# A change to a kernel

A Trainium2 kernel in raw Bass. Each change is traced through the code before it is run; then its result is given, and at the end why.

## The inputs

From the reference program:

~~~python
D_MODEL = 1024
BATCH = 1
SEQ = 512
DEPTH = 2
CHUNK = 64
N_MEM = 256
N_MIXERS = 4
EPS = 1e-6
ROPE_THETA = 10000.0
A_EXPAND = 128
A_HEADS = D_MODEL // A_EXPAND
A_KDIM = A_EXPAND
A_VDIM = D_MODEL // A_HEADS
A_WIDTH = A_HEADS * A_KDIM
B_KERNEL = 31
B_WIDTH = D_MODEL
C_HEAD_DIM = 64
C_Q_HEADS = D_MODEL // C_HEAD_DIM
C_GROUP = 8
C_KV_HEADS = C_Q_HEADS // C_GROUP
C_WINDOW = 128
C_WINDOW_CHUNKS = C_WINDOW // CHUNK
C_Q_WIDTH = C_Q_HEADS * C_HEAD_DIM
C_KV_WIDTH = C_KV_HEADS * C_HEAD_DIM
D_HEAD_DIM = 64
D_HEADS = D_MODEL // D_HEAD_DIM
D_WIDTH = D_HEADS * D_HEAD_DIM
D_QBLOCK = 128
X_HEADS = 4
X_HEAD_DIM = 128
X_WIDTH = X_HEADS * X_HEAD_DIM
MIX_WIDTH = D_MODEL
OUT_IN = MIX_WIDTH + X_WIDTH
A_IN = 4 * A_WIDTH + X_WIDTH
B_IN = 2 * B_WIDTH + X_WIDTH
C_IN = C_Q_WIDTH + 2 * C_KV_WIDTH + X_WIDTH
D_IN = 3 * D_WIDTH + D_HEADS + X_WIDTH
FFN_HIDDEN = -(-8 * D_MODEL // (3 * 256)) * 256
kernel_name = "hybrid_interleaved_streaming_trunk"
~~~

The reference program's inputs, by name, type and shape:

~~~text
x: float32 [1, 512, 1024]
mem: float32 [1, 256, 1024]
positions: int32 [1, 512]
norm_mix_g: float32 [2, 1024]
norm_ffn_g: float32 [2, 1024]
w_out: float32 [2, 1536, 1024]
xattn_w_kv: float32 [2, 1024, 1024]
ffn_w_gu: float32 [2, 1024, 5632]
ffn_w_down: float32 [2, 2816, 1024]
mem_norm_g: float32 [1024]
final_norm_g: float32 [1024]
a_w_in: float32 [1, 1024, 4608]
a_b_in: float32 [1, 4608]
a_lb_table: float32 [3, 1024]
a_onorm_g: float32 [1, 128]
b_w_in: float32 [1, 1024, 2560]
b_b_in: float32 [1, 2560]
b_dw_w: float32 [1, 31, 1024]
b_dw_b: float32 [1, 1024]
b_ln_g: float32 [1, 1024]
b_ln_b: float32 [1, 1024]
c_w_in: float32 [0, 1024, 1792]
c_b_in: float32 [0, 1792]
c_sinks: float32 [0, 16]
d_w_in: float32 [0, 1024, 3600]
d_b_in: float32 [0, 3600]
~~~

## The kernel

This version passes the check below. Parts that the changes do not touch are left out, as marked.

~~~python
from contextlib import ExitStack
import concourse.bass as bass
from concourse import mybir
F32 = mybir.dt.float32
F32R = mybir.dt.float32r
U32 = mybir.dt.uint32
ALU = mybir.AluOpType
ACT = mybir.ActivationFunctionType
AX_X = mybir.AxisListType.X
P = 128
EPS = 1e-6
CHUNK = 1024
def trunk(nc, x, mem, g_mix, g_ffn, w_out, w_kv, w_gu, w_down, g_mem, g_fin,
          a_w, a_b, a_lb, a_on, b_w, b_b, b_dw, b_dwb, b_lng, b_lnb, out):
    S, D = x.shape[1], x.shape[2]
    M = mem.shape[1]
    KT = D // P
    ST = S // P
    MT = M // P
    XH = 4
    XW = XH * P
    NH = D // P
# ... lines 23 to 34 left out
    rounds, pos = [], 0
    for r in range(KT):
# ... lines 37 to 42 stand in the diff
             ("mix1", pos), ("out1", MIXT), ("gu1", 2 * FT), ("down1", FT)]
    first, NCH = {}, 0
# ... lines 45 to 56 left out
    vec_rows, col, at = [], {}, 0
# ... lines 58 to 66 left out
    at = 0
# ... lines 68 to 81 left out
    with ExitStack() as ctx:
        where = [nc.sbuf_base + (-nc.sbuf_base) % 64]
        def place(name, shape, dt=F32, at=None):
            size = 4
            for n in shape[1:]:
                size *= n
            at = at and at + (-at) % 32
            if at is None:
                at = where[0]
                where[0] += size + (-size) % 32
            return nc.alloc_sbuf_tensor_at(name, shape, dt, offset=at)
        def sem(name):
# ... lines 94 to 99 stand in the diff
        hc = place("hc", [P, 2, 6])
        small = place("small", [P, 128])
        xT = place("xT", [P, KT, S])
        at_xg = where[0]
# ... lines 104 to 109 left out
        msq = place("msq", [P, S])
        sqsum = place("sqsum", [P, S])
        sq = place("sq", [P, 2, S])
        xgt = place("xgt", [P, 2, S])
        evt = place("evt", [P, 2, S])
        at_kv = where[0]
# ... lines 116 to 120 left out
        arena = where[0]
# ... lines 122 to 125 left out
        at_val = where[0]
        val = place("val", [P, ST, D])
        at_heads = where[0]
# ... lines 129 to 132 left out
        at_tail = where[0]
        tb = place("tb", [P, S])
        vh = place("vh", [P, 2, ST, P])
# ... lines 136 to 138 left out
        att = place("att", [P, ST, S], at=at_kv)
        vbias = place("vbias", [P, D], at=at_tail)
        xq = place("xq", [P, XH, S], at=at_heads)
        prob = place("prob", [P, ST, M], at=at_heads + 4 * XH * S)
        probT = place("probT", [P, MT, S], at=at_heads + 4 * XH * S + 4 * ST * M)
        memH = place("memH", [P, KT, M], F32R, at=arena)
        memL = place("memL", [P, KT, M], F32R, at=arena + 4 * KT * M)
        mrow = place("mrow", [P, MT, D], at=arena + 8 * KT * M)
        xrow = place("xrow", [P, ST, D], at=arena + 8 * KT * M + 4 * MT * D)
        vrow = place("vrow", [P, 4, P], at=arena + 8 * KT * M + 4 * MT * D + 4 * ST * D)
        msc = place("msc", [P, MT, D], at=at_val)
        y = place("y", [P, KT, S], at=at_val)
        PU = PAD + S + 2
        upad = place("upad", [P, PU], at=at_tail)
        upH = place("upH", [P, PU], F32R, at=at_tail + 4 * PU)
        upL = place("upL", [P, PU], F32R, at=at_tail + 8 * PU)
# ... lines 155 to 160 stand in the diff
        dgL = place("dgL", [P, 2, NTE, P], F32R, at=at_mixL + 8 * NTE * P)
        dwh = place("dwh", [P, TAPS * KT], F32R, at=at_tail + 12 * PU + 8 * S)
        dwl = place("dwl", [P, TAPS * KT])
        orow = place("orow", [P, ST, D], at=at_val)
        yT = place("yT", [P, KT, S], at=at_xg)
        assert max(where[0], arena + 8 * FT * S) <= nc.sbuf_usable_end, (where, nc.sbuf_usable_end)
        ps = ctx.enter_context(nc.psum_tensor("ps", [P, 8, 512], F32))
# ... lines 168 to 184 left out
        stat_done = sem("stat_done")
        ms_ready = sem("ms_ready")
# ... lines 187 to 192 stand in the diff
        hc_ready = sem("hc_ready")
        h_act = sem("h_act")
# ... lines 195 to 202 left out
        act_step, act_lo = sem("act_step"), sem("act_lo")
        c_sig, c_u, c_uhi, c_ulo, c_tap, c_y = (sem("c_sig"), sem("c_u"), sem("c_uhi"), sem("c_ulo"), sem("c_tap"),
# ... lines 205 to 215 stand in the diff
            return base + i * k, base // 2 + i * (k // 2), base % 2
        @block.sync
        def _(sp):
# ... lines 219 to 230 left out
            for c in range(2 * XH):
# ... lines 232 to 236 left out
                if n == 1:
                    for t in range(ST):
                        sp.dma_start(xrow[:, t, :], x[0, t * P:(t + 1) * P, :]).then_inc(s_x, 16)
                    sp.dma_start(vbias[:, :], a_b[0:1, 2 * D:3 * D].partition_broadcast(P)[:, 0, :]).then_inc(s_vb, 16)
            for layer in range(2):
                if layer == 0:
                    n = first["xq0"]
                    for c in range(XH):
                        fetch((n + c, c % 2), columns(a_w[0], 4 * D + c * P), P)
                    n = first["val"]
                    for c in range(2 * GT):
                        fetch((n + c, c % 2), rows(a_w[0], 2 * (c % GT), 2 * D + 512 * (c // GT)), 512)
# ... lines 249 to 285 left out
            sp.wait_ge(s_out, 16 * ST)
        @block.gpsimd
        def _(pool):
            step = [0]
            def link(ins):
                step[0] += 1
                ins.then_inc(s_pool, 1)
                pool.wait_ge(s_pool, step[0])
# ... lines 294 to 296 left out
            nc.gpsimd.memset(ones[:, :], 1.0).then_inc(s_const, 1)
            link(nc.gpsimd.memset(mask[:, :, :], 0.0))
            link(nc.gpsimd.tensor_copy(mask[:, 0, :], ident[:, :]))
            for lv in range(1, MASKED):
# ... lines 301 to 306 left out
                link(nc.gpsimd.affine_select(out=odd, in_=odd, compare_op=ALU.is_ge, fill=0.0, base=L - 1,
                                             pattern=[[2 * L, nb], [0, L]], channel_multiplier=-1))
            nc.gpsimd.memset(small[:, 127:128], 0.0).then_inc(s_const, 1)
            def sum_squares(norm, k0, k1):
                for k in range(max(k0, 1), k1):
# ... lines 312 to 314 left out
                    nc.gpsimd.tensor_tensor(sqsum[:, :], sqsum[:, :], sq[:, k % 2, :], ALU.add).then_inc(sq_sum, 1)
            def lo(base, i=0, k=0):
                num, half, par = at_chunk(base, i, k)
                pool.wait_ge(hi_ready, num + 1)
                nc.gpsimd.tensor_tensor(wL[:, par, :], raw[:, par, :], wH[:, par, :].bitcast(F32),
                                        ALU.subtract).then_inc(lo_ready, 1)
# ... lines 321 to 331 left out
            for m in range(0, KT, KT // 2):
                pool.wait_ge(m_hi, KT + m + KT // 2)
                nc.gpsimd.tensor_tensor(memL[:, m:m + KT // 2, :], memN[:, m:m + KT // 2, :],
                                        memH[:, m:m + KT // 2, :].bitcast(F32), ALU.subtract).then_inc(m_lo, KT // 2)
            nc.gpsimd.memset(upad[:, 0:PAD], 0.0)
            nc.gpsimd.memset(upad[:, PAD + S:PU], 0.0).then_inc(s_zero, 1)
            pool.wait_ge(lo_ready, first["mix1"] + 2)
            pool.wait_ge(c_dw, 1)
# ... lines 340 to 348 stand in the diff
                n = pe_taps[r]
                for dg, weights, at in ((dgH, cst, col["dw"]), (dgL, dwl, 0)):
                    w = weights[:, at:at + TAPS * KT].rearrange("p (t k) -> p t k", k=KT)[:, TAPS - n:, r:r + 1]
                    ins = nc.gpsimd.tensor_tensor(dg[:, r % 2, 0:n, :], ident[:, :].unsqueeze(1).broadcast_to([P, n, P]),
                                                  w.broadcast_to([P, n, P]), ALU.mult)
                ins.then_inc(c_diag, 1)
            diagonals(0)
# ... lines 356 to 367 stand in the diff
        def _(act):
            def hi(base, i=0, k=0):
# ... lines 370 to 375 left out
                nc.scalar.activation(wH[:, par, :], raw[:, par, :], ACT.Copy).then_inc(hi_ready, 1)
            def prep(norm, k):
                done = KT * norm + k
                if norm < 4:
                    act.wait_ge(xg_ready, done + 1)
                    nc.scalar.activation(xgH[:, k, :], xgt[:, k % 2, :], ACT.Copy).then_inc(xg_hi, 1)
# ... lines 382 to 386 left out
                elif k >= 3:
                    act.wait_ge(sq_sum, (KT - 1) * norm + k - 2)
                nc.scalar.activation(sqsum[:, :] if k == 0 else sq[:, k % 2, :], xT[:, k, :],
                                     ACT.Square).then_inc(sq_ready, 1)
            def root(norm):
                act.wait_ge(ms_ready, norm + 1)
                if norm in (0, 4):
                    ins = nc.scalar.activation(small[:, 68:68 + ST], small[:, 64:64 + ST], ACT.Sqrt)
# ... lines 395 to 397 left out
                nc.scalar.activation(rinv[:, :], msq[:, :], ACT.Sqrt).then_inc(r_ready, 1)
            def attn_exp(layer, h):
# ... lines 400 to 403 left out
                for t in range(ST):
                    ins = nc.scalar.activation(prob[:, t, :], ps[:, 6 + t // 2, (t % 2) * M:(t % 2 + 1) * M], ACT.Exp,
# ... lines 406 to 411 stand in the diff
                if a:
                    act.wait_ge(xo_done, a)
                nc.scalar.activation(probT[:, :, :], ps[:, 4:6, :], ACT.Copy).then_inc(pt_ready, 1)
            def attn_out(layer, h):
                a = XH * layer + h
                act.wait_ge(xo_done, a + 1)
                nc.scalar.activation(mixH[:, KT + h, :], ps[:, 4, :], ACT.Copy).then_inc(xo_hi, 1)
# ... lines 419 to 421 left out
            for t in range(MT):
                nc.scalar.activation(msc[:, t, :], mrow[:, t, :], ACT.Square,
                                     accum_out=small[:, t:t + 1]).then_inc(m_ss, 1)
# ... lines 425 to 427 left out
            nc.scalar.activation(small[:, 4:4 + MT], small[:, 2:2 + MT], ACT.Sqrt).then_inc(m_inv, 1)
            for k in range(KT):
                act.wait_ge(m_g, k + 1)
                nc.scalar.activation(memH[:, k, :], memN[:, k, :], ACT.Copy).then_inc(m_hi, 1)
            act.wait_ge(lbc, 3 + NLB)
            nc.scalar.activation(small[:, 16:16 + NLB * NH], small[:, 16:16 + NLB * NH], ACT.Exp).then_inc(lbe, 1)
# ... lines 434 to 436 left out
            for layer in range(2):
                if layer == 0:
# ... lines 439 to 453 left out
                    def head_out(h):
                        act.wait_ge(o_done, h + 1)
                        nc.scalar.activation(osq[:, :], ps[:, 4, :], ACT.Square).then_inc(o_sq, 1)
                        act.wait_ge(o_ms, h + 1)
                        nc.scalar.activation(oinv[:, :], oinv[:, :], ACT.Sqrt).then_inc(o_inv, 1)
# ... lines 459 to 478 left out
                else:
                    def query_bias(c):
# ... lines 481 to 486 stand in the diff
                            if kind == "gate" and r > XH:
                                attn_pt(1, r - XH - 1)
                                attn_out(1, r - XH - 1)
                            if kind == "K":
                                act.wait_ge(chunk_done, first["mix1"] + pos + 1)
                                nc.scalar.activation(KTs[1][:, c, :], ps[:, 6 + c % 2, 0:M], ACT.Copy).then_inc(e_free, 1)
                            if kind == "V" and c == XH - 1:
                                act.wait_ge(chunk_done, first["mix1"] + pos + 1)
                                nc.scalar.activation(VMs[1][:, :, :], ps[:, 4:4 + MT, :], ACT.Copy).then_inc(kv_done, 1)
                            if kind == "value":
# ... lines 497 to 502 left out
                                nc.scalar.activation(gate[:, :], evt[:, 0, :], ACT.Sigmoid, bias=cst[:, b:b + 1]).then_inc(c_sig, 1)
# ... lines 504 to 506 left out
                                    attn_exp(1, r - XH)
                                act.wait_ge(c_u, r + 1)
# ... lines 509 to 514 stand in the diff
                    if layer == 0 and c == 0:
                        head_out(NH - 2)
                    if layer == 0 and c == 3:
                        head_out(NH - 1)
# ... lines 519 to 534 stand in the diff
                            if k >= 2:
                                act.wait_ge(mix_lo, NH + k - 1)
                            nc.scalar.activation(evt[:, k % 2, :], xgt[:, k % 2, :], ACT.Silu,
                                                 scale=cst[:, col["lng"] + k:col["lng"] + k + 1],
                                                 bias=cst[:, col["lnb"] + k:col["lnb"] + k + 1]).then_inc(c_act, 1)
                            act.wait_ge(c_act, k + 2)
                            nc.scalar.activation(mixH[:, k, :], evt[:, k % 2, :], ACT.Copy).then_inc(mix_hi, 1)
                    for k in {NG - 1: (0, 1), NG: (2, 3), 2 * NG - 1: range(GT, KT)}.get(c, ()):
                        prep(2 * layer + 1, k)
                def ffn(b, i):
# ... lines 545 to 551 left out
                    nc.scalar.activation(xgt[:, 0, :], evt[:, 0, :], ACT.Silu).then_inc(silu_ready, 1)
# ... lines 553 to 575 left out
                if layer == 0:
                    for m in range(0, KT, KT // 2):
                        nc.scalar.activation(memH[:, m:m + KT // 2, :], memN[:, m:m + KT // 2, :],
                                             ACT.Copy).then_inc(m_hi, KT // 2)
            root(4)
            act.wait_ge(r_ready, 5)
            for t in range(ST):
                act.wait_ge(f_tr, KT)
                nc.scalar.activation(orow[:, t, GT * P:].rearrange("p (k c) -> p k c", c=P), ps[:, GT:KT, t * P:(t + 1) * P],
                                     ACT.Copy, scale=small[:, 68 + t:69 + t]).then_inc(f_row2, 1)
        @block.vector
        def _(dve):
            V = nc.vector
            own = [0]
            def link(ins):
                own[0] += 1
                ins.then_inc(lbc, 1)
                dve.wait_ge(lbc, own[0])
            def lo(base, i=0, k=0):
# ... lines 595 to 598 left out
                V.tensor_tensor(wL[:, par, :], raw[:, par, :], wH[:, par, :].bitcast(F32),
                                ALU.subtract).then_inc(lo_ready, 1)
            def gain(norm, k):
                done = KT * norm + k
                if norm == 4:
                    dve.wait_ge(x_upd, done + 1)
                    V.tensor_scalar(yT[:, k, :], xT[:, k, :], cst[:, col["fin"] + k:col["fin"] + k + 1], None,
                                    ALU.mult).then_inc(f_y, 1)
# ... lines 607 to 612 left out
                V.tensor_scalar(xgt[:, k % 2, :], xT[:, k, :], cst[:, col[name] + k:col[name] + k + 1], None,
                                ALU.mult).then_inc(xg_ready, 1)
            def gain_lo(norm, k):
# ... lines 616 to 618 left out
                V.tensor_tensor(xgL[:, k, :], xgt[:, k % 2, :], xgH[:, k, :].bitcast(F32),
                                ALU.subtract).then_inc(xg_lo, 1)
            def renew(norm, ks):
                for k in ks:
                    V.tensor_tensor(xT[:, k, :], ps[:, k, :], xT[:, k, :], ALU.add).then_inc(x_upd, 1)
# ... lines 624 to 627 left out
            def mean_square(norm):
                dve.wait_ge(stat_done, norm + 1)
                if norm in (0, 4):
                    link(V.tensor_scalar(small[:, 64:64 + ST], ps[:, 7 if norm else 3, 0:ST], 1.0 / D, EPS, ALU.mult, ALU.add))
                    ins = V.reciprocal(small[:, 64:64 + ST], small[:, 64:64 + ST])
# ... lines 633 to 635 left out
                link(V.tensor_scalar(msq[:, :], ps[:, 4 if norm == 2 else 2, :], 1.0 / D, EPS, ALU.mult, ALU.add))
                V.reciprocal(msq[:, :], msq[:, :]).then_inc(ms_ready, 1)
            def scaled(par):
                return V.tensor_tensor(evt[:, par, :], ps[:, par, :], rinv[:, :], ALU.mult)
            def attn_max(layer, h):
                a = XH * layer + h
                dve.wait_ge(sc_done, a + 1)
                link(V.reduce_max(small[:, 88:88 + ST], ps[:, 6:8, :].rearrange("p b (t m) -> p (b t) m", m=M), AX_X))
                V.tensor_scalar(small[:, 80:80 + ST], small[:, 88:88 + ST], -XSCALE, None,
                                ALU.mult).then_inc(mx_ready, 1)
# ... lines 646 to 651 stand in the diff
                                ALU.mult).then_inc(p_norm, 1)
            def attn_lo(layer, h):
                a = XH * layer + h
                dve.wait_ge(xo_hi, a + 1)
                V.tensor_tensor(mixL[:, KT + h, :], ps[:, 4, :], mixH[:, KT + h, :].bitcast(F32),
                                ALU.subtract).then_inc(xo_lo, 1)
            dve.wait_ge(m_ss, MT)
            link(V.tensor_scalar(small[:, 2:2 + MT], small[:, 0:MT], 1.0 / D, EPS, ALU.mult, ALU.add))
            V.reciprocal(small[:, 2:2 + MT], small[:, 2:2 + MT]).then_inc(m_ms, 1)
# ... lines 661 to 663 left out
            for t in range(MT):
                V.tensor_scalar(mrow[:, t, :], mrow[:, t, :], small[:, 4 + t:5 + t], None, ALU.mult).then_inc(m_row, 1)
# ... lines 666 to 668 left out
            for k in range(KT):
                dve.wait_ge(m_tr, k + 1)
                V.tensor_scalar(memN[:, k, :], ps[:, 4 + k % 4, 0:M], cst[:, col["mem"] + k:col["mem"] + k + 1],
                                None, ALU.mult).then_inc(m_g, 1)
                dve.wait_ge(m_hi, k + 1)
                V.tensor_tensor(memL[:, k, :], memN[:, k, :], memH[:, k, :].bitcast(F32),
                                ALU.subtract).then_inc(m_lo, 1)
            table = [cst[:, col[f"lb{r}"]:col[f"lb{r}"] + NH] for r in range(NLB)]
            shifted = small[:, 16:16 + NLB * NH].rearrange("p (r h) -> p r h", h=NH)
            top = small[:, 8:8 + NH]
            link(V.tensor_tensor(top, table[0], table[1], ALU.max))
            link(V.tensor_tensor(top, top, table[2], ALU.max))
            for r in range(NLB):
                link(V.tensor_tensor(shifted[:, r, :], table[r], top, ALU.subtract))
# ... lines 683 to 690 left out
            V.tensor_tensor(dwl[:, :], cst[:, col["dw"]:col["dw"] + TAPS * KT], dwh[:, :].bitcast(F32), ALU.subtract).then_inc(c_dw, 1)
# ... lines 692 to 703 left out
            for layer in range(2):
                if layer == 0:
# ... lines 706 to 717 left out
                    for h in range(XH):
# ... lines 719 to 723 left out
                        if c % GT == GT - 1:
                            dve.wait_ge(chunk_done, n + c + 1)
                            for t in range(ST):
                                V.scalar_tensor_tensor(out=val[:, t, 512 * (c // GT):512 * (c // GT + 1)], in0=ps[:, t, :],
                                                       scalar=small[:, 68 + t:69 + t],
                                                       in1=vbias[:, 512 * (c // GT):512 * (c // GT + 1)],
                                                       op0=ALU.mult, op1=ALU.add).then_inc(v_done, 1)
# ... lines 731 to 734 left out
                    def level(lv, h, q):
# ... lines 736 to 741 left out
                        if lv == 0:
                            V.tensor_tensor(A, A, fb[:, q, :], ALU.mult).then_inc(lv_ready, 1)
                        elif lv <= 8:
# ... lines 745 to 750 left out
                            ins = V.tensor_tensor(Be, Be, T[:, :, 1:2].broadcast_to([P, nb, L]), ALU.mult)
                            if lv <= 7:
                                ins = V.tensor_tensor(sums(lv), T[:, :, 0], T[:, :, 1], ALU.mult)
# ... lines 754 to 764 left out
                    def out_ms(h):
                        dve.wait_ge(o_stat, h + 1)
                        V.tensor_scalar(oinv[:, :], ps[:, 5, :], 1.0 / P, EPS, ALU.mult, ALU.add).then_inc(o_step, 1)
                        dve.wait_ge(o_step, 4 * h + 1)
                        V.reciprocal(oinv[:, :], oinv[:, :]).then_inc(o_ms, 1)
                    def out_split(h, q):
                        dve.wait_ge(o_inv, h + 1)
                        V.tensor_tensor(mixt[:, :], ps[:, 4, :], oinv[:, :], ALU.mult).then_inc(o_step, 1)
                        dve.wait_ge(o_step, 4 * h + 2)
                        V.scalar_tensor_tensor(out=mixt[:, :], in0=mixt[:, :], scalar=cst[:, col["a_on"]:col["a_on"] + 1],
                                               in1=gb[:, q, :], op0=ALU.mult, op1=ALU.mult).then_inc(o_step, 1)
                        dve.wait_ge(o_step, 4 * h + 3)
                        V.tensor_scalar(mixH[:, bass.ds(h, 1), :], mixt[:, :].unsqueeze(1), 1.0, None, ALU.mult).then_inc(o_step, 1)
                        dve.wait_ge(o_step, 4 * h + 4)
                        V.tensor_tensor(mixL[:, bass.ds(h, 1), :], mixt[:, :].unsqueeze(1),
                                        mixH[:, bass.ds(h, 1), :].bitcast(F32), ALU.subtract).then_inc(mix_lo, 1)
                    def head(b, i=0, k=0):
# ... lines 782 to 784 left out
                        V.tensor_scalar(hc[:, q, :].unsqueeze(2), headc[:, :, bass.ds(h, 1)], 1.0, None, ALU.mult).then_inc(hc_ready, 1)
                        if b == 0:
                            dve.wait_ge(xq_ready, XH)
                            dve.wait_ge(v_done, 2 * ST)
# ... lines 789 to 803 left out
                        V.tensor_scalar(vh[:, q, :, :], val[:, :, bass.ds(h * P, P)], 1.0, None, ALU.mult).then_inc(k_ready, 1)
                    def forget(h, q):
                        dve.wait_ge(hc_ready, h + 1)
                        dve.wait_ge(h_act, 3 * h + 1)
                        V.tensor_scalar(fb[:, q, :], fb[:, q, :], hc[:, q, 5:6], hc[:, q, 4:5], ALU.mult, ALU.add).then_inc(t_ready, 1)
                        dve.wait_ge(t_ready, h + 1)
                        V.tensor_scalar(kb[:, q, :], fb[:, q, :], -1.0, 1.0, ALU.mult, ALU.add)
# ... lines 811 to 815 left out
                else:
                    tapped = [0]
                    def taps(r, t0, t1):
                        for t in range(t0, t1):
                            w = cst[:, col["dw"] + t * KT + r:col["dw"] + t * KT + r + 1]
                            u = upad[:, t:t + S]
# ... lines 822 to 831 stand in the diff
                        dve.wait_ge(c_tap, tapped[0])
                        dve.wait_ge(c_pe, r + 1)
                        V.tensor_tensor(y[:, r, :], ps[:, tap_bank(r), :], y[:, r, :], ALU.add).then_inc(c_y, 1)
# ... lines 835 to 838 left out
                    for r in range(KT):
# ... lines 840 to 850 left out
                        if r > XH:
                            attn_lo(1, r - XH - 1)
# ... lines 853 to 859 stand in the diff
                        dve.wait_ge(c_u, r + 1)
# ... lines 861 to 874 stand in the diff
                                dve.wait_ge(chunk_done, first["mix1"] + pos + 1)
# ... lines 876 to 881 stand in the diff
                    if layer == 0 and c < 3:
                        for lv in range(4 * c, min(4 * c + 4, LV)):
# ... lines 884 to 891 left out
                    if c == 0:
                        dve.wait_ge(lo_ready, n + c + 2)
# ... lines 894 to 914 stand in the diff
                                                ALU.subtract).then_inc(mix_lo, 1)
                        if c == 2:
                            dve.wait_ge(mix_hi, KT)
                            V.tensor_tensor(mixL[:, KT - 1, :], evt[:, (KT - 1) % 2, :], mixH[:, KT - 1, :].bitcast(F32),
                                            ALU.subtract).then_inc(mix_lo, 1)
# ... lines 920 to 923 left out
                def ffn(b, i):
# ... lines 925 to 943 left out
                    V.tensor_tensor(xgt[:, 1, :], evt[:, 1, :], xgt[:, 0, :], ALU.mult).then_inc(act_step, 1)
                    dve.wait_ge(act_step, 2 * m + 1)
                    V.tensor_scalar(actH[:, bass.ds(j, 1), :], xgt[:, 1, :].unsqueeze(1), 1.0, None, ALU.mult).then_inc(act_step, 1)
                    dve.wait_ge(act_step, 2 * m + 2)
                    V.tensor_tensor(actL[:, bass.ds(j, 1), :], xgt[:, 1, :].unsqueeze(1), actH[:, bass.ds(j, 1), :].bitcast(F32),
                                    ALU.subtract).then_inc(act_lo, 1)
# ... lines 950 to 973 left out
            for t in range(ST):
                V.tensor_scalar(orow[:, t, 0:GT * P].rearrange("p (k c) -> p k c", c=P), ps[:, 0:GT, t * P:(t + 1) * P],
                                small[:, 68 + t:69 + t], None, ALU.mult).then_inc(f_row, 1)
        @block.tensor
        def _(pe):
            mm = nc.tensor.matmul
# ... lines 980 to 1013 left out
            def stat(norm):
# ... lines 1015 to 1021 left out
                mm(ps[:, 4 if norm == 2 else 2, :], ones[:, :], sqsum[:, :], start=True, stop=True).then_inc(stat_done, 1)
# ... lines 1023 to 1026 left out
            def attn_scores(layer, h):
                a = XH * layer + h
                pe.wait_ge(xq_ready, a + 1)
                if a:
                    pe.wait_ge(p_norm, a)
# ... lines 1032 to 1035 left out
            def attn_turn(layer, h):
                a = XH * layer + h
                pe.wait_ge(p_norm, a + 1)
# ... lines 1039 to 1050 left out
            def tile_taps(r):
                pe.wait_ge(c_diag, r + 1)
                pe.wait_ge(c_ulo, r + 1)
                if r >= 2:
                    pe.wait_ge(c_y, r - 1)
# ... lines 1056 to 1059 left out
                ins.then_inc(c_pe, 1)
# ... lines 1061 to 1087 left out
            for c in range(2 * XH):
# ... lines 1089 to 1092 left out
                if c == 0:
                    pe.wait_ge(s_x, 16 * ST)
# ... lines 1095 to 1100 left out
            for layer in range(2):
# ... lines 1102 to 1107 left out
                if layer == 0:
# ... lines 1109 to 1112 left out
                    for c in range(2 * GT):
# ... lines 1114 to 1117 left out
                        if c == GT:
                            pe.wait_ge(v_done, ST)
# ... lines 1120 to 1131 left out
                    pe.wait_ge(v_done, 2 * ST)
# ... lines 1133 to 1163 left out
                    def head_stat(h, first_head):
# ... lines 1165 to 1167 left out
                        mm(ps[:, 5, :], ones[:, :], osq[:, :], start=True, stop=True).then_inc(o_stat, 1)
# ... lines 1169 to 1185 left out
                else:
                    pe.wait_ge(tile_free, tile0["mix1"])
                    for r in range(KT):
                        for pos, kind, c in rounds[r]:
                            num = first["mix1"] + pos
                            if kind in ("gate", "value"):
                                bank = int(kind == "value")
                                tile_chunk(num, tile0["mix1"] + 2 * r + bank, bank=bank, ready=2 if num == first["mix1"] else None)
                                if pos == 0:
                                    stat(2)
# ... lines 1196 to 1201 stand in the diff
                                if c == 0:
                                    pe.wait_ge(ms_ready, 3)
                                memory_values(num, c)
                            else:
                                e = c if kind == "K" else XH + c
                                if e >= 2:
                                    pe.wait_ge(e_free, e - 1)
                                mem_in = (memH, memL) if kind == "K" else None
                                if kind == "K" and c == 0:
                                    pe.wait_ge(m_lo, 2 * KT)
                                tile_chunk(num, None, bank=6 + c % 2, other=mem_in, width=M if mem_in else S)
                        if r >= XH:
                            if r == XH:
# ... lines 1215 to 1220 stand in the diff
                pe.wait_ge(tile_free, tile0[f"gu{layer}"])
                for c, (g, kp) in enumerate(out_order[layer]):
                    if kp >= KT // 2 and (layer, c) != (1, 1):
                        pe.wait_ge(xo_lo, XH * layer + 2 * (kp - KT // 2) + 2)
                    elif kp < KT // 2:
# ... lines 1226 to 1230 left out
                        beside = lambda p: head_stat(NH - 1, False) if p == 0 else None
                    if layer == 1 and c == 1:
# ... lines 1233 to 1247 stand in the diff
                stat(2 * layer + 1)
                tile_chunk(n + 1, t0 + 1)
# ... lines 1250 to 1301 left out
~~~

## The check

Each version is built for the chip and then run in the instruction-level simulator with its race detector on. The run must end, and the outputs must be finite and agree with the reference within bounds. A version can fail by a data race, a semaphore race, a deadlock, NaN or inf, wrong values, a read of memory that it has not written, or a refusal by the build. The simulator fills memory that was never written with NaN and refuses most reads of bytes that still belong to an earlier tile. The race detector takes semaphore waits and drains, with what follows from them, as order. Queue order serves between TensorE's matmuls and transposes, except in the row-tile case below; on another engine it does not order a compute instruction's write after an earlier compute instruction's read, whatever the distance. It also counts as data races, when nothing orders them, two engines on one PSUM bank and 32-partition quadrant, reads included; two matmuls from different row tiles of one tiling mode into one bank and quadrant; and two Pool instructions in which different Q7 cores both read or both write the same 16 partitions, the cores being counted from each operand's start partition. A wait on an engine's compute instruction covers its earlier compute instructions. Most reads of SBUF or PSUM bytes last written under another tensor's name are refused, padding included.

## Change 1, to the kernel above

~~~diff
--- before.py
+++ after.py
@@ -37,6 +37,8 @@
         kinds = [("gate", r), ("value", r)] + extra[r]
         rounds.append([(pos + i, kind, c) for i, (kind, c) in enumerate(kinds)])
         pos += len(kinds)
+    MID = KT // 2
+    centre = [[]] * 5 + [[0, 1], [2, 3, 4], [5, 6]]
     pe_taps = [4, 3, 3, 3, 7, 8, 8, 8]
     sizes = [("kv0", 2 * XH), ("xq0", XH), ("val", 2 * GT), ("head", 3 * NH),
              ("out0", MIXT), ("gu0", 2 * FT), ("down0", FT),
@@ -94,6 +96,7 @@
             return ctx.enter_context(nc.semaphore(name))
         ident = place("ident", [P, P])
         ones = place("ones", [P, P])
+        at_mask = where[0]
         mask = place("mask", [P, MASKED, P])
         cst = place("cst", [P, NCOL])
         headc = place("headc", [P, 6, NH])
@@ -155,6 +158,10 @@
         gate = place("gate", [P, S], at=at_tail + 12 * PU)
         mu = place("mu", [P, S], at=at_tail + 12 * PU + 4 * S)
         NTE = max(pe_taps)
+        ysum = mu
+        y2 = place("y2", [P, S], at=at_mask)
+        rsd = place("rsd", [P, S], at=at_mask)
+        mid = place("mid", [P, S], at=at_mask + 4 * S)
         at_mixL = arena + 4 * MIXT * S
         assert 16 * NTE * P <= 4 * KT * S
         dgH = place("dgH", [P, 2, NTE, P], F32R, at=at_mixL)
@@ -187,6 +194,7 @@
         r_ready = sem("r_ready")
         xq_ready = sem("xq_ready")
         sc_done, mx_ready, p_exp, p_norm = sem("sc_done"), sem("mx_ready"), sem("p_exp"), sem("p_norm")
+        p_inv = sem("p_inv")
         pt_done, pt_ready, xo_done, xo_hi, xo_lo = (sem("pt_done"), sem("pt_ready"), sem("xo_done"),
                                                     sem("xo_hi"), sem("xo_lo"))
         v_done = sem("v_done")
@@ -205,11 +213,16 @@
                                                 sem("c_y"))
         c_dw, c_diag, c_pe = sem("c_dw"), sem("c_diag"), sem("c_pe")
         e_free = sem("e_free")
-        c_pool, c_mu, c_cent, c_sq, c_var, c_act, c_norm = (sem("c_pool"), sem("c_mu"), sem("c_cent"), sem("c_sq"),
-                                                            sem("c_var"), sem("c_act"), sem("c_norm"))
+        c_sum = sem("c_sum")
+        c_mid_pe, c_mid = sem("c_mid_pe"), sem("c_mid")
+        c_cent, c_sq, c_sqs = sem("c_cent"), sem("c_sq"), sem("c_sqs")
+        c_mu, c_var, c_less = sem("c_mu"), sem("c_var"), sem("c_less")
+        c_act, c_norm = sem("c_act"), sem("c_norm")
         f_y, f_tr, f_row, f_row2, s_out = sem("f_y"), sem("f_tr"), sem("f_row"), sem("f_row2"), sem("s_out")
         block = ctx.enter_context(nc.Block())
         HEADS_LOOP = (NH - 2) // 2
+        def square_slot(k):
+            return (sq if k % 4 < 2 else xgt)[:, k % 2, :]
         def tap_bank(r):
             return 7 if r == KT - 1 else 2 + r % 2
         def at_chunk(base, i=0, k=0):
@@ -340,9 +353,19 @@
             def sum_tile(k):
                 pool.wait_ge(c_y, k + 1)
                 if k > 1:
-                    pool.wait_ge(c_pool, k - 1)
-                nc.gpsimd.tensor_tensor(mu[:, :], (y[:, 0, :] if k == 1 else mu[:, :]), y[:, k, :],
-                                        ALU.add).then_inc(c_pool, 1)
+                    pool.wait_ge(c_sum, k - 1)
+                nc.gpsimd.tensor_tensor(ysum[:, :], (y[:, 0, :] if k == 1 else ysum[:, :]), y[:, k, :],
+                                        ALU.add).then_inc(c_sum, 1)
+            def centre_tile(k):
+                pool.wait_ge(c_mid, 1)
+                pool.wait_ge(c_sum, k)
+                nc.gpsimd.tensor_tensor(y[:, k, :], y[:, k, :], mid[:, :], ALU.subtract).then_inc(c_cent, 1)
+            def square_sum(k):
+                pool.wait_ge(c_sq, k + 1)
+                if k > 1:
+                    pool.wait_ge(c_sqs, k - 1)
+                nc.gpsimd.tensor_tensor(sqsum[:, :], (square_slot(0) if k == 1 else sqsum[:, :]), square_slot(k),
+                                        ALU.add).then_inc(c_sqs, 1)
             def diagonals(r):
                 if r >= 2:
                     pool.wait_ge(c_pe, r - 1)
@@ -356,12 +379,28 @@
             for r in range(KT):
                 for pos, kind, c in rounds[r]:
                     lo(first["mix1"] + pos + 2)
-                    if kind == "gate" and r < KT - 1:
-                        diagonals(r + 1)
-                if r >= 3:
-                    sum_tile(r - 2)
-            sum_tile(KT - 2)
-            sum_tile(KT - 1)
+                    if kind == "gate":
+                        for k in centre[r - 1]:
+                            if k:
+                                square_sum(k)
+                        if r == KT - 1:
+                            centre_tile(centre[r][0])
+                        else:
+                            for k in centre[r]:
+                                centre_tile(k)
+                            diagonals(r + 1)
+                        if r >= 2:
+                            sum_tile(r - 1)
+                        if r == KT - 1:
+                            for k in centre[r][1:]:
+                                centre_tile(k)
+                    if kind == "value":
+                        pool.wait_ge(c_uhi, r + 1)
+                        if r:
+                            pool.wait_ge(c_pe, r)
+                        nc.gpsimd.tensor_tensor(upL[:, :], upad[:, :], upH[:, :].bitcast(F32), ALU.subtract).then_inc(c_ulo, 1)
+            for k in centre[KT - 1]:
+                square_sum(k)
             sum_squares(3, 0, KT)
             sum_squares(4, 0, KT)
         @block.scalar
@@ -406,6 +445,11 @@
                                                bias=small[:, 80 + t:81 + t], scale=XSCALE,
                                                accum_out=small[:, 84 + t:85 + t])
                 ins.then_inc(p_exp, 1)
+                if layer:
+                    act.wait_ge(p_inv, h + 1)
+                    for t in range(ST):
+                        ins = nc.scalar.activation(prob[:, t, :], prob[:, t, :], ACT.Copy, scale=small[:, 92 + t:93 + t])
+                    ins.then_inc(p_norm, 1)
             def attn_pt(layer, h):
                 a = XH * layer + h
                 act.wait_ge(pt_done, a + 1)
@@ -481,6 +525,11 @@
                         act.wait_ge(e_free, XH + c + 1)
                         b = col["b_b"] + 2 * KT + c
                         nc.scalar.activation(xq[:, c, :], xgt[:, c % 2, :], ACT.Identity, bias=cst[:, b:b + 1]).then_inc(xq_ready, 1)
+                    def square(k):
+                        act.wait_ge(c_cent, k + 1)
+                        if k >= 4:
+                            act.wait_ge(c_sqs, max(k - 4, 1))
+                        nc.scalar.activation(square_slot(k), y[:, k, :], ACT.Square).then_inc(c_sq, 1)
                     for r in range(KT):
                         for pos, kind, c in rounds[r]:
                             hi(first["mix1"] + pos + 2)
@@ -509,6 +558,11 @@
                                 if r:
                                     act.wait_ge(c_pe, r)
                                 nc.scalar.activation(upH[:, :], upad[:, :], ACT.Copy).then_inc(c_uhi, 1)
+                                if r == XH:
+                                    act.wait_ge(c_mid_pe, 1)
+                                    nc.scalar.activation(mid[:, :], ps[:, 5, :], ACT.Copy, scale=1.0 / (MID * P)).then_inc(c_mid, 1)
+                                for k in centre[r]:
+                                    square(k)
                 n = first[f"out{layer}"]
                 NG = MIXT // 2
                 for c in range(2 * NG):
@@ -519,16 +573,11 @@
                     hi(n + c + 2)
                     if layer == 1 and c == 0:
                         attn_pt(1, XH - 1)
+                        square(KT - 1)
                         attn_out(1, XH - 1)
                     if layer == 1 and c == 1:
-                        for k in range(KT):
-                            act.wait_ge(c_cent, k + 1)
-                            if k >= 2:
-                                act.wait_ge(c_sq, k)
-                                act.wait_ge(c_var, k - 1)
-                            nc.scalar.activation(sq[:, k % 2, :], y[:, k, :], ACT.Square).then_inc(c_sq, 1)
                         act.wait_ge(c_norm, 1)
-                        nc.scalar.activation(mu[:, :], msq[:, :], ACT.Sqrt).then_inc(c_act, 1)
+                        nc.scalar.activation(rsd[:, :], msq[:, :], ACT.Sqrt).then_inc(c_act, 1)
                     if layer == 1 and 1 <= c <= 3:
                         for k in {1: range(0, 6), 2: range(6, 8), 3: range(0)}[c]:
                             act.wait_ge(c_norm, k + 2)
@@ -646,6 +695,9 @@
             def attn_norm(layer, h):
                 a = XH * layer + h
                 dve.wait_ge(p_exp, a + 1)
+                if layer:
+                    V.reciprocal(small[:, 92:92 + ST], small[:, 84:84 + ST]).then_inc(p_inv, 1)
+                    return
                 link(V.reciprocal(small[:, 92:92 + ST], small[:, 84:84 + ST]))
                 V.tensor_tensor(prob[:, :, :], prob[:, :, :],
                                 small[:, 92:92 + ST].unsqueeze(2).broadcast_to([P, ST, M]),
@@ -822,10 +874,12 @@
                             if t == 0:
                                 b = col["dwb"] + r
                                 ins = V.tensor_scalar(y[:, r, :], u, w, cst[:, b:b + 1], ALU.mult, ALU.add)
+                            elif t == 1:
+                                ins = V.tensor_scalar(y2[:, :], u, w, None, ALU.mult)
                             else:
-                                dve.wait_ge(c_tap, tapped[0])
-                                ins = V.scalar_tensor_tensor(out=y[:, r, :], in0=u, scalar=w, in1=y[:, r, :],
-                                                             op0=ALU.mult, op1=ALU.add)
+                                dve.wait_ge(c_tap, tapped[0] - 1)
+                                to = y2[:, :] if t % 2 else y[:, r, :]
+                                ins = V.scalar_tensor_tensor(out=to, in0=u, scalar=w, in1=to, op0=ALU.mult, op1=ALU.add)
                             ins.then_inc(c_tap, 1)
                             tapped[0] += 1
                     def add_taps(r):
@@ -853,7 +907,7 @@
                         dve.wait_ge(c_sig, r + 1)
                         dve.wait_ge(tile_free, tile0["mix1"] + 2 * r + 2)
                         if r:
-                            dve.wait_ge(c_uhi, r)
+                            dve.wait_ge(c_ulo, r)
                         b = col["b_b"] + r
                         V.scalar_tensor_tensor(out=upad[:, PAD:PAD + S], in0=evt[:, 1, :], scalar=cst[:, b:b + 1],
                                                in1=gate[:, :], op0=ALU.add, op1=ALU.mult).then_inc(c_u, 1)
@@ -861,14 +915,13 @@
                         taps(r, 0, 2)
                         if r >= XH:
                             attn_max(1, r - XH)
-                        dve.wait_ge(c_uhi, r + 1)
-                        if r:
-                            dve.wait_ge(c_pe, r)
-                        V.tensor_tensor(upL[:, :], upad[:, :], upH[:, :].bitcast(F32), ALU.subtract).then_inc(c_ulo, 1)
                         taps(r, 2, last // 2)
                         if r >= XH:
                             attn_norm(1, r - XH)
                         taps(r, last // 2, last)
+                        dve.wait_ge(c_tap, tapped[0])
+                        V.tensor_tensor(y[:, r, :], y[:, r, :], y2[:, :], ALU.add).then_inc(c_tap, 1)
+                        tapped[0] += 1
                         for pos, kind, c in rounds[r]:
                             if kind == "q":
                                 dve.wait_ge(e_free, XH + c)
@@ -876,6 +929,8 @@
                                 if c >= 2:
                                     dve.wait_ge(xq_ready, XH + c - 1)
                                 V.tensor_tensor(xgt[:, c % 2, :], ps[:, 6 + c % 2, :], rinv[:, :], ALU.mult).then_inc(e_free, 1)
+                def less(k):
+                    V.tensor_tensor(y[:, k, :], y[:, k, :], mu[:, :], ALU.subtract).then_inc(c_less, 1)
                 n = first[f"out{layer}"]
                 NG = MIXT // 2
                 for c in range(2 * NG):
@@ -894,21 +949,36 @@
                     lo(n + c + 2)
                     if layer == 1 and c == 0:
                         add_taps(KT - 1)
+                        dve.wait_ge(c_y, KT)
+                        dve.wait_ge(c_sum, KT - 2)
+                        V.tensor_tensor(ysum[:, :], ysum[:, :], y[:, KT - 1, :], ALU.add).then_inc(c_sum, 1)
+                        dve.wait_ge(c_sum, KT - 1)
+                        V.tensor_tensor(y[:, KT - 1, :], y[:, KT - 1, :], mid[:, :], ALU.subtract).then_inc(c_cent, 1)
+                        dve.wait_ge(c_sq, KT)
+                        dve.wait_ge(c_sqs, KT - 2)
+                        V.tensor_tensor(sqsum[:, :], sqsum[:, :], square_slot(KT - 1), ALU.add).then_inc(c_sqs, 1)
                         attn_lo(1, XH - 1)
+                        dve.wait_ge(c_mu, 1)
+                        link(V.scalar_tensor_tensor(out=mu[:, :], in0=ps[:, 6, :], scalar=1.0 / D, in1=mid[:, :],
+                                                    op0=ALU.mult, op1=ALU.subtract))
+                        link(V.tensor_tensor(msq[:, :], mu[:, :], mu[:, :], ALU.mult))
+                        dve.wait_ge(c_var, 1)
+                        link(V.scalar_tensor_tensor(out=msq[:, :], in0=ps[:, 7, :], scalar=1.0 / D, in1=msq[:, :],
+                                                    op0=ALU.mult, op1=ALU.subtract))
+                        link(V.tensor_scalar(msq[:, :], msq[:, :], 0.0, EPS, ALU.max, ALU.add))
+                        V.reciprocal(msq[:, :], msq[:, :]).then_inc(c_norm, 1)
+                        for k in range(3):
+                            less(k)
                     if layer == 1 and c == 1:
-                        dve.wait_ge(c_mu, 1)
-                        link(V.tensor_scalar(mu[:, :], ps[:, 4, :], 1.0 / D, None, ALU.mult))
-                        for k in range(KT):
-                            V.tensor_tensor(y[:, k, :], y[:, k, :], mu[:, :], ALU.subtract).then_inc(c_cent, 1)
-                        dve.wait_ge(c_var, KT)
-                        link(V.tensor_scalar(msq[:, :], ps[:, 5, :], 1.0 / D, EPS, ALU.mult, ALU.add))
-                        V.reciprocal(msq[:, :], msq[:, :]).then_inc(c_norm, 1)
                         dve.wait_ge(c_act, 1)
                     if layer == 1 and 1 <= c <= 2:
                         for k in {1: range(0, 6), 2: range(6, 8)}[c]:
                             if k >= 2:
                                 dve.wait_ge(c_act, k)
-                            V.tensor_tensor(xgt[:, k % 2, :], y[:, k, :], mu[:, :], ALU.mult).then_inc(c_norm, 1)
+                            dve.wait_ge(c_less, k + 1)
+                            V.tensor_tensor(xgt[:, k % 2, :], y[:, k, :], rsd[:, :], ALU.mult).then_inc(c_norm, 1)
+                            if k + 3 < KT:
+                                less(k + 3)
                             if k >= 1:
                                 dve.wait_ge(mix_hi, k)
                                 V.tensor_tensor(mixL[:, k - 1, :], evt[:, (k - 1) % 2, :], mixH[:, k - 1, :].bitcast(F32),
@@ -1196,6 +1266,8 @@
                                 if kind == "gate" and r:
                                     tile_taps(r - 1)
                                 if kind == "gate" and r > XH:
+                                    if r == XH + 1:
+                                        pe.wait_ge(c_mid, 1)
                                     attn_turn(1, r - XH - 1)
                                     attn_values(1, r - XH - 1)
                             elif kind == "V":
@@ -1215,6 +1287,9 @@
                                 pe.wait_ge(kv_done, 2)
                                 pe.wait_ge(e_free, 2 * XH)
                             attn_scores(1, r - XH)
+                        if r == XH:
+                            pe.wait_ge(c_sum, MID - 1)
+                            mm(ps[:, 5, :], ones[:, :], ysum[:, :], start=True, stop=True).then_inc(c_mid_pe, 1)
                     pe.wait_ge(c_y, KT - 1)
                 n = first[f"out{layer}"]
                 NG = MIXT // 2
@@ -1233,15 +1308,14 @@
                         tile_taps(KT - 1)
                         attn_turn(1, XH - 1)
                         attn_values(1, XH - 1)
+                        pe.wait_ge(c_sum, KT - 1)
+                        mm(ps[:, 6, :], ones[:, :], ysum[:, :], start=True, stop=True).then_inc(c_mu, 1)
+                        pe.wait_ge(c_y, KT)
+                        pe.wait_ge(c_sqs, KT - 1)
+                        mm(ps[:, 7, :], ones[:, :], sqsum[:, :], start=True, stop=True).then_inc(c_var, 1)
                         pe.wait_ge(xo_lo, 2 * XH)
                     group_chunk(n + c, GT * g, lambda kk: (mixH[:, 2 * kp + kk, :], mixL[:, 2 * kp + kk, :]),
                                 c % NG == 0, c % NG == NG - 1, between=beside)
-                    if layer == 1 and c == 1:
-                        pe.wait_ge(c_pool, KT - 1)
-                        mm(ps[:, 4, :], ones[:, :], mu[:, :], start=True, stop=True).then_inc(c_mu, 1)
-                        for k in range(KT):
-                            pe.wait_ge(c_sq, k + 1)
-                            mm(ps[:, 5, :], ones[:, :], sq[:, k % 2, :], start=(k == 0), stop=(k == KT - 1)).then_inc(c_var, 1)
                 n = first[f"gu{layer}"]
                 t0 = tile0[f"gu{layer}"]
                 tile_chunk(n, t0, ready=2 * layer + 1)
~~~

### Trace

**Step 1. The hunks in order.**
- Setup: `MID = 4`, and `centre = [[]] * 5 + [[0, 1], [2, 3, 4], [5, 6]]`, eight entries indexed by round.
- Placement: `y2` and `rsd` at `at_mask`; `mid` at `at_mask + 4 * S`; `ysum` is another Python name for `mu`.
- Semaphores: `p_inv`, `c_sum`, `c_mid_pe`, `c_mid`, `c_sqs`, `c_less`; `c_pool` goes. `square_slot` spreads squares over `sq` and `xgt`.
- Pool: `sum_tile` on `c_sum`, new `centre_tile` and `square_sum`, a new round loop, and the `upL` subtraction with `c_ulo`.
- ACT: layer 1 softmax scaling, `square(k)`, the `mid` copy from bank 5, `rsd`.
- DVE: reciprocal only in layer 1, taps on two accumulators, `upL` removed, the tail of the statistics, `less`.
- PE: `mid` matmul in bank 5, sums in banks 6 and 7, old bank 4 and 5 statistics removed.

**Step 2. Space at `at_mask`.** Do `y2` and `mid` fit inside `mask`? With S = 512 each takes 2048 bytes per partition, 4096 together. `mask` takes 512 × MASKED bytes, so MASKED = 8 is needed. The line that sets MASKED is left out, so this is not settled by printed lines.

**Step 3. The two-accumulator taps.** Instruction t is issued with `tapped[0]` = base + t and waits for base + t − 1, which covers instructions 0 to t − 2.
- t = 2 waits for base + 1, so t = 0, which wrote `y[:, r, :]`, is done.
- t = 3 waits for base + 2, so t = 1, which wrote `y2`, is done.
- A middle trip, t = 10, updates `y` last written at t = 8 and waits for base + 9, which covers t = 8.

The closing add waits for all taps, and it increments `c_tap` itself.

Can `y2` be overwritten in round r + 1 while that add still reads it? `add_taps` waits on `c_tap, tapped[0]`, which includes the add. Its calls for r < 7 are in lines not shown, so the position of that wait is not visible.

**Step 4. `upL` on Pool.** Pool waits `c_uhi, r + 1`, and for r > 0 `c_pe, r`, before it writes. DVE now waits `c_ulo, r` before it rewrites `upad`, which covers Pool's read, and Pool's `c_uhi` wait covers ACT's read too. The operands are SBUF only, so GpSimd may use them; the Trainium skill's PSUM page bars it only from PSUM. That hunk holds.

**Step 5. Shared counters of Pool and DVE.** `c_sum` gets six increments from Pool (`sum_tile(1)` to `sum_tile(6)`), then DVE waits for 6 and adds the seventh.

`c_cent` looks weaker: Pool's `centre_tile(6)` comes after `sum_tile(6)`, so `c_sum >= 6` does not order it before DVE's increment. Could DVE's increment satisfy ACT's `c_cent, 7`? ACT issues `hi(n + 2)` only after `square(5)` and `square(6)` have passed their waits. DVE calls `lo(n + c + 2)` before this tail. If its hidden wait matches Pool's printed `hi_ready, num + 1`, the order exists. No finding from here.

**Step 6. Pool's round loop by hand.** The lines are:

`for k in centre[r - 1]:` / `if k:` / `square_sum(k)`, under `if kind == "gate":`.

- Last trip, r = 7: `centre[6]` = [2, 3, 4], so square sums 2, 3, 4 run. After the loop `centre[7]` gives 5 and 6.
- Middle trip, r = 6: `centre[5]` = [0, 1], so only `square_sum(1)` runs. At r = 5, `centre[4]` is empty.
- First trip, r = 0: the index is −1. Python takes the last entry of the eight, `centre[7]` = [5, 6].

Does something keep r = 0 out? `kinds = [("gate", r), ("value", r)] + extra[r]` puts a gate in every round, `for r in range(KT)` starts at 0, and the only test is `if k`, which 5 and 6 satisfy. The list has 5 + 3 = 8 entries, so no index error is raised. Both calls are emitted.

**Step 7. What the stray calls wait for.** `square_sum(5)` begins with `pool.wait_ge(c_sq, 6)`, followed by `pool.wait_ge(c_sqs, 4)`. `c_sqs` is new, and at this place both are 0.

`c_sq` is raised only by ACT's `square(k)`, called from `for k in centre[r]` on ACT, where r is not negative: first at r = 5. `square(0)` first does `act.wait_ge(c_cent, 1)`. Before the tail, `c_cent` is raised only by Pool's `centre_tile`, which stands at r = 5 and later in the same Pool queue, behind the blocked wait. DVE's own `c_cent` increment needs `c_sum >= KT - 1`, whose first six come from Pool's `sum_tile` calls, also behind the wait.

So Pool waits for ACT, and ACT needs Pool. No other increment can free it: `c_sq` has no other writer, and the `c_sqs, 4` wait would also fail, as no earlier `square_sum` has run.

**Step 8. Where the other engines stop.** In round 0 Pool has done only `lo(first["mix1"] + 2)`. It never does `diagonals(1)`, the second `lo`, or `upL` with `c_ulo` 1. PE's `tile_taps(0)` waits `c_ulo, 1`, and DVE in round 1 waits `c_ulo, 1`. All queues drain to standing waits; the program cannot end. The blocking is independent of timing.

**Step 9. The remaining places, briefly.**
- `rsd` shares bytes with `y2`, but ACT writes it after `c_norm, 1`, which DVE raises after its last `y2` read, and DVE reads `rsd` after `c_act`. It closes.
- ACT's in-place scaling of `prob` follows `p_inv`, which DVE raises after waiting `p_exp`, so the Exp writes are covered.
- `mid` in bank 5 is read by ACT under `c_mid_pe`, and PE waits `c_mid, 1` before `attn_turn` reuses the banks.
- `square_slot` reuse in `xgt` beside the query bias cannot be fully followed with lines left out. None of these is reached after round 0 stops.

**Step 10. Weighing.** The fault met first is the Pool wait for `c_sq` at 6 in round 0 of layer 1, produced by `centre[-1]`. It occurs on every schedule and before any of the doubtful overlaps in the later rounds. The forecast is a run that does not end: Pool blocked in `square_sum(5)`, ACT's squares never reached, PE and DVE held on `c_ulo`. The unseen value of MASKED and the shared `c_cent` are weaker and later risks.

Verdict before the run: it deadlocks (chance of passing: 3 in 100).

### Result

The version deadlocked.

~~~text
DeadlockException: Deadlock detected!
simulate(): machine quiescent with 42 timeline(s) still parked — deadlock:
  core 0 I-1438: parked on SemWait { wait: SyncWait { sync_type: semaphore, id: 101, ant_name: Some("landed1"), wait_mode: sem_ge_imm, wait_value: Some(1024), wait_reg: None }, receive_overhead_ns: 4 }
  core 0 I-2965: parked on SemWait { wait: SyncWait { sync_type: semaphore, id: 104, ant_name: Some("chunk_done"), wait_mode: sem_ge_imm, wait_value: Some(128), wait_reg: None }, receive_overhead_ns: 7 }
  core 0 I-345: parked on SemWait { wait: SyncWait { sync_type: semaphore, id: 103, ant_name: Some("lo_ready"), wait_mode: sem_ge_imm, wait_value: Some(126), wait_reg: None }, receive_overhead_ns: 0 }
  core 0 I-5920: parked on SemWait { wait: SyncWait { sync_type: semaphore, id: 103, ant_name: Some("lo_ready"), wait_mode: sem_ge_imm, wait_value: Some(126), wait_reg: None }, receive_overhead_ns: 29 }
[cut]
~~~

## Trying a fix

Steps 6 to 8 found it. With `first["mix1"]` likely 122, `lo_ready` 126 is round 0's value split, behind Pool's blocked `square_sum(5)`; `chunk_done` 128 and `landed1` 1024 lie further downstream. The list is cut. Repair must skip `centre[-1]` only at `r == 0`.

~~~diff
--- before.py
+++ after.py
@@ -381,5 +381,5 @@
                     lo(first["mix1"] + pos + 2)
                     if kind == "gate":
-                        for k in centre[r - 1]:
+                        for k in (centre[r - 1] if r else []):
                             if k:
                                 square_sum(k)
~~~

Round 0 now emits no square sum. Rounds 6 and 7 emit 1 and 2 to 4, the tail 5 and 6: six Pool increments of `c_sqs`, as DVE's wait for `KT - 2` expects, and each follows its squares. Later rounds run for the first time, so the hidden `MASKED`, the place of `add_taps`, and `xgt` shared with the query bias remain risks. The printed waits otherwise close, which makes a pass likely. Chance of passing: 80 in 100.

The patched version passed the check.

The pass confirms that guarding `centre[r - 1]` at r = 0 removes the deadlock, and that no other hidden fault stops this check. The patch cures the fault, adds no wait and gives up no part of the change. The patched version was not run on a chip. The value 122 and the place of `chunk_done` and `landed1` downstream rest on left-out lines. If 122 holds, `lo_ready` 126 comes from the `lo` that Pool issues in round 0's value step. With `pos` at 1, `lo(first["mix1"] + pos + 2)` splits the chunk two places further on, not round 0's value chunk. No other printed index goes negative this way.

## Why change 1 failed

The deciding rule is the code's own: Python's index −1 names the last entry, and a queue halts at a wait whose count only its own later work can bring about. Before the change Pool's round loop read no earlier round's list, and its sums stood under `if r >= 3:`. A chip would hang too; the Trainium skill's page on debugging hangs names unsatisfiable semaphore waits as a cause.

The trace in hindsight. The forecast before the run was right, by the right cause. Steps 6 and 7 decided it. One phrase in step 7 is incomplete: `square(k)` is "called from `for k in centre[r]`" on ACT; ACT also calls `square(KT - 1)` directly in the out1 loop, though that too waits for `c_cent`, so the cycle stands.

Step 10 holds PE and DVE on `c_ulo`, which the printed lines do not support. In round 1 DVE waits for `tile_free, tile0["mix1"] + 2 * r + 2` before `c_ulo`; that apparently needs round 1's value chunk, whose `lo` stands behind the block. PE's actual stop depends on `extra`, which is left out. Step 2 (MASKED) and step 5 (the hidden `lo` wait) rested on left-out lines. The patched version keeps that placement and that shared `c_cent`, and passed in the simulator, which settles nothing about a chip.

To carry over. When a loop body starts to use the previous round's list entry, evaluate the index at the first trip: in Python `[r - 1]` at r = 0 silently yields the last entry, and waits on work from the end can block the queue that must produce it.
